# A change to a kernel

A Trainium2 kernel in raw Bass. Each change is traced through the code before it is run; then its result is given, and at the end why.

## The inputs

From the reference program:

~~~python
D_MODEL = 1024
BATCH = 1
SEQ = 512
DEPTH = 1
CHUNK = 64
Q_BLOCK = 128
HEAD_DIM = 64
FOX_HEADS = D_MODEL // 2 // HEAD_DIM
RWKV_HEADS = D_MODEL // 2 // HEAD_DIM
FOX_WIDTH = FOX_HEADS * HEAD_DIM
RWKV_WIDTH = RWKV_HEADS * HEAD_DIM
MIX_WIDTH = FOX_WIDTH + RWKV_WIDTH
DECAY_LORA = 64
AAA_LORA = 64
GATE_LORA = 160
D_FF = ((8 * D_MODEL // 3 + 255) // 256) * 256
NORM_EPS = 1e-6
LNX_EPS = 64e-5
FOX_COLS = 3 * FOX_WIDTH + FOX_HEADS
RWKV_COLS = 3 * RWKV_WIDTH + DECAY_LORA + AAA_LORA + GATE_LORA
W_IN_COLS = FOX_COLS + RWKV_COLS
HG_HEADS = 8
HG_DK = 128
HG_DV = 128
HG_CHUNK = 64
RET_HEADS = 4
RET_DK = 256
RET_DV = 512
RET_CHUNK = 128
ROPE_BASE = 10000.0
PEER_HEADS = 8
PEER_NKEYS = 128
PEER_N_EXPERTS = PEER_NKEYS * PEER_NKEYS
PEER_QDIM = 256
PEER_HALF = PEER_QDIM // 2
PEER_TOPK = 16
PEER_BLOCK = 128
IN_WIDTH = (2 * HG_HEADS * HG_DK + 2 * HG_HEADS * HG_DV + 2 * RET_HEADS * RET_DK
            + 2 * RET_HEADS * RET_DV + 2 * D_MODEL)
def setup_inputs(seed=0):
    out = dict(first_inputs(seed))
    for name, value in second_inputs(seed + 1).items():
        if name != "x":
            out[name + "_2"] = value
    return out
def setup_inputs(seed=0):
    import zlib
    import numpy as np
    out = dict(_drawn_inputs(seed))
    spreads = {}
    factors = {'rwkv_w_up': 8.0,
     'rwkv_ln_w': 2.92,
     'rwkv_ln_b': 2.941,
     'ffn_norm_post': 3.296,
     'norm_mix_w_2': 3.634,
     'hg_norm_w_2': 22.739,
     'norm_ffn_w_2': 29.352,
     'final_norm_w_2': 7.695}
    for name, (base, spread) in spreads.items():
        noise = np.random.default_rng([zlib.crc32(name.encode()), seed]).standard_normal(out[name].shape)
        drawn = base * np.exp(spread * noise) if base else spread * noise
        out[name] = __import__('jax').numpy.asarray(drawn.astype(out[name].dtype))
    for name, factor in factors.items():
        out[name] = (out[name] * factor).astype(out[name].dtype)
    return out
~~~

## The kernel

This version passes the check below. Parts that the changes do not touch are left out, as marked.

~~~python
from contextlib import ExitStack
import numpy as np
import concourse.bass as bass
from concourse import mybir
ALU = mybir.AluOpType
ACT = mybir.ActivationFunctionType
AX = mybir.AxisListType
F32 = mybir.dt.float32
F32R = mybir.dt.float32r
U32 = mybir.dt.uint32
P = 128
T = 512
D = 1024
KD = D // P
# ... lines 15 to 20 left out
KF = FF // P
HG_H, HG_D = 8, 128
# ... lines 23 to 33 left out
N_FOX = 13
N_RW = 14
B_FOX = 0
B_RW = B_FOX + N_FOX
B_WOUT = B_RW + N_RW
B_FFN = B_WOUT + KD
B_DOWN = B_FFN + 2 * KF
B_HG = B_DOWN + 3 * KD
B_RET = B_HG + 4 * HG_H
# ... lines 43 to 71 left out
        self.eng, self.sem, self.n, self.loop = eng, sem, 0, 0
    def go(self, ins):
        self.n += 1
        ins.then_inc(self.sem, 1)
    def sync(self):
        self.eng.wait_ge(self.sem, self.n + self.loop)
# ... lines 78 to 86 left out
def build(nc, xt, par_d, cst_d, sel_d, rot_d, rmask_d, small_d, keys_d, wstream, gates_d, hidden_d, out):
    with ExitStack() as ctx:
        def sb(name, shape, dt=F32):
            return ctx.enter_context(nc.sbuf_tensor(name, shape, dt))
        def sem(name):
            return ctx.enter_context(nc.semaphore(name))
# ... lines 93 to 114 left out
        bank = [ctx.enter_context(nc.psum_tensor(f"bank{b}", [P, 512], F32)) for b in range(8)]
        stat = sb("stat", [P, 96])
        roots = sb("roots", [P, 2, TT * 8])
        lbt = sb("lbt", [P, 4, 8])
        dch = sb("dch", [P, 6, 4 * NCH])
        def tile(i):
            return arena[:, i, :]
        def cc(name):
            a, w = CCOL[name]
            return cst[:, a:a + w]
# ... lines 125 to 153 left out
        sq_ready, sum_ready, root_ready = sem("squares_ready"), sem("sums_ready"), sem("root_ready")
        sq_used = sem("squares_used")
# ... lines 156 to 158 left out
        lb_ready = sem("lower_bound")
# ... lines 160 to 175 left out
        ft_ready, ft_out, fo_ready, fo_out = sem("fox_pT_psum"), sem("fox_pT"), sem("fox_out_psum"), sem("fox_out")
        rw_inv, rw_inv_out = sem("rwkv_inverse_roots"), sem("rwkv_roots_spread")
# ... lines 178 to 183 stand in the diff
        gst = [sem("gates_stored0"), sem("gates_stored1")]
        hst = [sem("hidden_stored0"), sem("hidden_stored1")]
# ... lines 186 to 189 left out
        def xr(k):
            return xres[:, k, :]
# ... lines 192 to 207 left out
        HS = [[42, 41, 40, 43, 44, 45, 46, 47], [70, 49, 48, 71, 72, 73, 74, 50]]
        ORW = 66
# ... lines 210 to 215 stand in the diff
        ROW1, ROW1_SQ, ROW1_INV, ROW_T = 70, 69, 74, 71
        MS = [40, 41, 42, 43, 44, 45, 46, 47]
        GND, GNS, GNR = 40, 44, 70
        HGT = dict(F=16, LF=17, K=18, CU=19, CC=20, EP=21, EM=22, I=23, G=24, Q=25, KD=26, QD=27, IT=28, KT=29,
# ... lines 220 to 225 stand in the diff
        PST, PBIG, PTT = 48, 20, 28
        UT = 72
# ... lines 228 to 251 left out
        def _(pe):
# ... lines 253 to 262 left out
            def three(out_, n, k, x, start, stop):
                wh, wl = ring_hi[:, n % RING, k * P:(k + 1) * P], ring_lo[:, n % RING, k * P:(k + 1) * P]
                pe.matmul(out_, wh, x[0], start=start, stop=False, skip_group_check=True)
                pe.matmul(out_, wh, x[1], start=False, stop=False, skip_group_check=True)
                return pe.matmul(out_, wl, x[0], start=False, stop=stop, skip_group_check=True)
            def keep_clock(b, count):
                r = B_WOUT % RING
                for _ in range(count):
                    pe.matmul(bank[b][:, :], ring_hi[:, r, 0:P], ring_hi[:, r, 0:T], start=True, stop=True, skip_group_check=True)
# ... lines 272 to 284 left out
            def norm_sum(i, k):
                pe.wait_ge(sq_ready, KD * i + k + 1)
# ... lines 287 to 292 stand in the diff
            def xs_chunks(u):
# ... lines 294 to 302 stand in the diff
                for k in range(KD):
                    mm = three(bank[n % 2][:, :], n, k, XS[k], k == 0, k == KD - 1)
                mm.then_inc(block_used, 1)
            q = N_FOX + N_RW
            def rw_quarter(i):
                n, part = N_FOX + 2 + i // 4, i % 4
# ... lines 309 to 315 left out
            for s in range(TT):
                pe.wait_ge(evac, N_FOX)
                for m in range(NPAIR):
                    tr = pe.transpose(bank[4 + s][:, m * P:(m + 1) * P], tile(VF0 + m)[:, s * P:(s + 1) * P], cc("ident"))
# ... lines 320 to 322 left out
            pe.wait_ge(evac, N_FOX + 2)
# ... lines 324 to 335 left out
            def chunks(dst, l, r):
                for j in range(2):
                    for c in range(NCH):
                        g, p = c // 2, c % 2
                        mm = pe.matmul(quad(dst, p, j, g), quad(l, p, j, g), quad(r, p, j, g), start=True, stop=True,
                                       skip_group_check=True)
                return mm
            units = [(h, t) for h in range(8) for t in range(TT)]
            def fox_scores(u):
# ... lines 345 to 356 left out
                pe.matmul(b[:, 0:n], tile(Q0 + m)[rows, t * P:(t + 1) * P], tile(K0 + m)[rows, 0:n],
                          start=True, stop=False, skip_group_check=True)
                sel = selr[32:40, h // 4, (h % 4) * P:(h % 4 + 1) * P]
                for part in range(2):
                    pe.matmul(b[:, 0:n], sel, cumr[32:40, part, 0:n], start=False, stop=False, skip_group_check=True)
                pe.matmul(b[:, t * P:n], maskr[:, 0, 0:P], maskr[:, 0, P:2 * P], start=False, stop=True,
                          skip_group_check=True).then_inc(fs_ready, 1)
            def fox_out(u):
# ... lines 365 to 369 left out
                if u < N_RW - 2:
                    rw_quarter(4 * u)
# ... lines 372 to 378 stand in the diff
                    pe.wait_ge(ft_out, u)
                for s in range(t + 1):
                    tr = pe.transpose(bt[:, s * P:(s + 1) * P], tile(PR[u % 3])[:, s * P:(s + 1) * P], cc("ident"))
                tr.then_inc(ft_ready, 1)
                if u < N_RW - 2:
                    rw_quarter(4 * u + 2)
                    rw_quarter(4 * u + 3)
            def fox_values(u):
# ... lines 387 to 392 left out
                for s in range(t + 1):
                    mm = pe.matmul(bo[e * HD:(e + 1) * HD, t * P:(t + 1) * P], tile(VT0 + s)[:, h * HD:(h + 1) * HD],
                                   tile(PT0 + u % 2)[:, s * P:(s + 1) * P], start=(s == 0), stop=(s == t),
                                   skip_group_check=True)
                mm.then_inc(fo_ready, 1)
            def head_sums(b, m, src):
                for t in range(TT):
                    mm = pe.matmul(bank[b][:, t * 8 + 2 * m:t * 8 + 2 * m + 2], src[:, t * P:(t + 1) * P],
                                   cc("bones").rearrange("p (e d) -> p e d", e=2)[:, :, 0], start=True, stop=True,
                                   skip_group_check=True)
# ... lines 403 to 407 left out
            def rw_prepare(u):
# ... lines 409 to 426 left out
                if u in (17, 21, 25, 29):
# ... lines 428 to 430 left out
                    pe.matmul(bank[1][:, :], cc("bones"), tile(RKR), start=True, stop=True).then_inc(rw_pe, 1)
# ... lines 432 to 596 left out
            for m in range(NPAIR):
                pe.wait_ge(rw_act, ba + m + 1)
                pe.matmul(bank[4 + m][:, :], cc("bmean"), tile(YY + m), start=True, stop=True).then_inc(rw_pe, 1)
# ... lines 600 to 604 left out
            def w_out_block(b):
                n, part = B_WOUT + b, b // 2 % 2
# ... lines 607 to 622 left out
                spread(GNR, m, 4 + m).then_inc(rw_inv_out, 1)
            w_out_block(1)
# ... lines 625 to 632 stand in the diff
                ready(B_FFN + j)
            for k in range(KD):
                pe.wait_ge(xs_ready, 2 * KD + k + 1)
                if k == KD - 1:
                    norm_sum(2, k)
                for j in range(3):
                    mm = three(bank[(q + j) % NBANK][:, :], B_FFN + j, k, XS[k], k == 0, k == KD - 1)
                    if k == KD - 1:
                        mm.then_inc(block_used, 1)
                if k < KD - 1:
                    norm_sum(2, k)
            product(q + 3, [(B_FFN + 3, KD)], XS)
            with pe.Fori(1, KF // 2) as i:
                for j in range(4):
                    product(q + j, [(B_FFN + j, KD)], XS, i, 4, 4)
            q += 2 * KF
            pe.wait_ge(ffn_pair, KF + 2)
            for k in range(KD):
# ... lines 651 to 659 stand in the diff
                for j in range(3):
                    product(q + j, [(B_HG + j, KD)], XS, h, 4, 4, xs_chunks(3) if j == 0 else None)
                pe.wait_ge(evac, h * 4 + q + 2)
                for g in range(TT):
                    tr = pe.transpose(bank[4][:, g * P:(g + 1) * P], tile(H_["I"])[:, g * P:(g + 1) * P], cc("ident"))
                tr.then_inc(hg_pe, 1)
                pe.wait_ge(hg_dve, h * 6 + 4)
                for g in range(TT):
                    tr = pe.transpose(bank[5][:, g * P:(g + 1) * P], tile(H_["KD"])[:, g * P:(g + 1) * P], cc("ident"))
                tr.then_inc(hg_pe, 1)
                for g in range(TT):
                    cols = slice(g * P, (g + 1) * P)
                    mm = pe.matmul(bank[6][:, cols], tile(H_["KD"])[:, cols], tile(H_["QD"])[:, cols],
                                   start=True, stop=True, skip_group_check=True)
                mm.then_inc(hg_pe, 1)
                pe.wait_ge(hg_act, h * 6 + 4)
                for c in range(NCH - 1):
                    rows = slice((c % 2) * C, (c % 2 + 1) * C)
                    mm = pe.matmul(bank[4 + c % 2][:, (c // 2) * P:(c // 2 + 1) * P], v4(tile(H_["KT"]))[rows, c // 2, :],
                                   v4(tile(H_["IT"]))[rows, c // 2, :], start=True, stop=True, skip_group_check=True)
# ... lines 680 to 682 left out
                for g in range(TT):
                    cols = slice(g * P, (g + 1) * P)
                    pe.matmul(bank[7][:, cols], v4(tile(H_["IT"]))[:, g, :], tile(H_["AM"])[:, cols],
                              start=True, stop=False, skip_group_check=True)
# ... lines 687 to 692 left out
                pe.matmul(bank[6][:, :], cc("ones"), tile(H_["SQ"]), start=True, stop=True).then_inc(hg_pe, 1)
            q += 4 * HG_H
            R_ = RTT
            with pe.Fori(0, RET_H) as h:
                for j in range(8):
                    product(q + j, [(B_RET + j, KD)], XS, h, 12, 12)
                def v_by_token(s):
                    if s >= 2:
                        pe.wait_ge(rt_act, h * 9 + s - 1)
                    else:
                        pe.wait_ge(evac, h * 12 + q + 8)
                    for j in range(4):
                        tr = pe.transpose(bank[4 + 3 * (s % 2)][:, j * P:(j + 1) * P], tile(R_["VF"] + j)[:, s * P:(s + 1) * P],
                                          cc("ident"))
                    tr.then_inc(rt_pe, 1)
                def scores(s):
# ... lines 709 to 714 left out
                    for j in range(2):
                        mm = pe.matmul(b[:, 0:n], tile(R_["KR"] + j)[:, s * P:(s + 1) * P], tile(R_["QR"] + j)[:, s * P:T],
                                       start=(j == 0), stop=(j == 1))
                    mm.then_inc(rt_pe, 1)
# ... lines 719 to 726 left out
                for j in range(4):
                    product(q + 8 + j, [(B_RET + 8 + j, KD)], XS, h, 12, 12)
                    if j == 0:
                        pe.wait_ge(rt_dve, h * 12 + 1 + 8)
# ... lines 731 to 745 stand in the diff
                product(q, [(n, KD)], XS)
                product(q + 1, [(n + 1, KD)], XS)
                product(q + 2, [(n + 2, KD)], OHL[:8], chunk_wait=(lambda c: pe.wait_ge(o_ready, c + 1)) if k == 0 else None)
                product(q + 3, [(n + 3, KD), (n + 4, KD)], OHL[8:],
                        chunk_wait=(lambda c: pe.wait_ge(o_ready, 8 + c + 1)) if k == 0 else None)
                q += 4
# ... lines 752 to 764 stand in the diff
            for t in range(TT):
                for n in range(16):
                    if t and n % 4 == 0:
                        pe.wait_ge(tk_act, 4 * (t - 1) + n // 4 + 1)
                    mm = pe.matmul(bank[4 + n // 4][:, (n % 4) * P:(n % 4 + 1) * P], tile(PQ + n)[:, t * P:(t + 1) * P],
                                   keys[:, n * P:(n + 1) * P], start=True, stop=True, skip_group_check=True)
# ... lines 771 to 773 left out
            with pe.Fori(0, TT) as t:
# ... lines 775 to 778 left out
                for j in range(3):
                    tr = pe.transpose(bank[4][:, j * P:(j + 1) * P], pairs[:, j, :], cc("ident"))
# ... lines 781 to 784 left out
            pe.sem_inc(oh_pe, NHOT)
            with pe.Fori(0, NTG // 2) as i:
                for b in range(2 * NU_GATES):
                    product(q + b, [(n + b, KD)], XS, i, 2 * NU_GATES, 2 * NU_GATES)
                    for u in (2 * b, 2 * b + 1):
                        pe.wait_ge(oh_dve, i * 16 + u + 1)
                        pe.wait_ge(oh_act, i * 16 + u + 1)
                        for j in range(4):
                            dst = bank[5 + u % 2][:, j * P:(j + 1) * P]
                            pe.matmul(dst, oneH[:, u % NHOT, j, :], oneB[:, u % NHOT, j, :], start=True, stop=False,
                                      skip_group_check=True)
                            mm = pe.matmul(dst, oneL[:, u % NHOT, j, :], oneB[:, u % NHOT, j, :], start=False, stop=True,
                                           skip_group_check=True)
# ... lines 798 to 825 left out
            norm_sums(6, KD)
        @block.scalar
        def _(act):
            st = Steps(act, act_s)
            def A(out_, in_, f, **kw):
                return act.activation(out_, in_, f, **kw)
# ... lines 832 to 836 left out
            act.dma_start(arena[:, SMALL:SMALL + 3, :], small_d).then_inc(in_small, 16)
# ... lines 838 to 848 stand in the diff
            def norm_squares(i, src, first_wait):
                for k in range(KD):
                    first_wait(k)
                    norm_square(i, k, src)
                norm_root(i)
            def xs_hi(src, wait):
                for k in range(KD):
                    wait(k)
                    A(XS[k][0], src(k), ACT.Copy).then_inc(hi_ready, 1)
            def norm_hi(i, count):
                xs_hi(lambda k: tile(NORM[i][2] + k % 2), lambda k: act.wait_ge(scaled, count + k + 1))
            def dense(n, it=0, per=0):
                r = n % RING
                act.wait_ge(loaded[r], it * (4 * per) + 16 * (n // RING + 1))
                A(ring_hi[:, r, :], ring[:, r, :], ACT.Copy).then_inc(dense_hi, 1)
# ... lines 864 to 866 left out
            for k in range(KD):
                act.wait_ge(in_x[k // 2], 16)
                A(XS[k][0], xr(k), ACT.Copy, scale=pp("attn_pre", k)).then_inc(hi_ready, 1)
            dense(1)
# ... lines 871 to 878 stand in the diff
            st(A(z, z, ACT.Exp, scale=-1.0))
            A(z, z, ACT.Ln, bias=1.0).then_inc(fc_ln, 1)
            for n in range(N_FOX, N_FOX + 4):
                dense(n)
            q = N_FOX + N_RW
# ... lines 884 to 917 left out
            def rw_prepare(u):
                if u < N_RW:
                    dense(N_FOX + 4 + u)
                if u == 12:
                    act.wait_ge(shifted, 11)
                    for m in range(NPAIR):
                        A(tile(DT4[m]), tile(RK + m), ACT.Square, scale=pp("k_k", m)).then_inc(rw_act, 1)
# ... lines 925 to 931 left out
                if u in (14, 20, 24, 28):
# ... lines 933 to 939 left out
                    A(dch[:, 0, m * NCH:(m + 1) * NCH], ch(tile(EL[3]))[:, :, MID], ACT.Exp, scale=-E_HALF).then_inc(exp_ready, 1)
# ... lines 941 to 982 left out
            for m in range(NPAIR):
                act.wait_ge(rw_dve, bd + m + 1)
                A(tile(GNS + m), tile(GND + m), ACT.Square).then_inc(rw_act, 1)
# ... lines 986 to 992 left out
            for k in range(KD):
                if k == 2:
                    dense(B_WOUT + 6)
                if k == 4:
                    dense(B_WOUT + 7)
                    dense(B_FFN)
                    dense(B_FFN + 1)
                if k == 6:
                    dense(B_FFN + 2)
                act.wait_ge(block_used, B_WOUT + 4 * (k // 4) + 2 + k % 4 // 2 + 1)
                A(tile(MO[1] + k), bank[q % NBANK][:, :], ACT.Copy).then_inc(evac, 1)
                q += 1
                act.wait_ge(evac, q)
                norm_square(1, k, lambda k: tile(MO[1] + k))
            act.wait_ge(sum_ready, 2)
            A(tile(ROW1), bank[SUMS[1]][:, :], ACT.Sqrt, scale=1.0 / D, bias=pp("eps")).then_inc(root_ready, 1)
            for k in range(KD):
                act.wait_ge(resid_ready, k + 1)
                A(XS[k][0], xr(k), ACT.Copy, scale=pp("ffn_pre", k)).then_inc(hi_ready, 1)
                if k >= 2:
                    act.wait_ge(sq_used, (KD - 1) * 2 + k - 1)
                A(tile(NORM[2][0] + k % 2), xr(k), ACT.Square).then_inc(sq_ready, 1)
                if k == 4:
                    dense(B_FFN + 3)
            act.wait_ge(root_arg, 1)
            A(tile(NORM[2][0]), tile(ROW1_SQ), ACT.Sqrt, scale=1.0 / D).then_inc(root_ready, 1)
            with act.Fori(0, KF // 2) as i:
                for j in range(2):
                    act.wait_ge(evac, i * 4 + (q + 2 * j + 1))
                    A(gu[:, 2 * j, :], gu[:, 2 * j, :], ACT.Silu).then_inc(ffn_silu, 1)
                    dense(B_FFN + 2 * j + 4, i, 4)
# ... lines 1024 to 1029 stand in the diff
                    if b:
                        dense(B_DOWN + b + 3)
                A(tile(MO[3] + k), bank[q % NBANK][:, :], ACT.Copy).then_inc(evac, 1)
                q += 1
                act.wait_ge(evac, q)
                norm_square(3, k, lambda k: tile(MO[3] + k))
            norm_root(3)
            norm_squares(4, xr, lambda k: act.wait_ge(resid_ready, KD + k + 1))
# ... lines 1038 to 1045 stand in the diff
                A(tile(H_["F"]), bank[q % NBANK][:, :], ACT.Sigmoid).then_inc(evac, 1)
                dense(B_HG + 3, h, 4)
# ... lines 1048 to 1050 left out
                A(dch[:, 4, 0:NCH], ch(tile(H_["CU"]))[:, :, MID], ACT.Exp).then_inc(hg_exp, 1)
                A(tile(H_["EP"]), tile(H_["CC"]), ACT.Exp).then_inc(hg_exp, 1)
                A(tile(H_["EM"]), tile(H_["CC"]), ACT.Exp, scale=-1.0).then_inc(hg_act, 1)
# ... lines 1054 to 1067 left out
                A(tile(H_["SQ"]), bank[7][:, :], ACT.Square).then_inc(hg_act, 1)
# ... lines 1069 to 1071 left out
            R_ = RTT
            act.wait_ge(hg_dve, 6 * HG_H + 1)
            with act.Fori(0, RET_H) as h:
                for j in range(8):
                    act.wait_ge(block_used, h * 12 + B_RET + j + 1)
                    if j == 0:
                        act.wait_ge(rt_dve, h * 12 + 1)
# ... lines 1079 to 1096 stand in the diff
                if k == 9:
                    act.wait_ge(rt_dve, 12 * RET_H + 1)
# ... lines 1099 to 1118 left out
            for k in range(KD):
# ... lines 1120 to 1123 left out
                A(XG[k][0], xr(k), ACT.Copy, scale=pp("ffn_norm", k)).then_inc(xg_hi, 1)
# ... lines 1125 to 1128 left out
            for k in range(2 * PEER_H - 1):
                act.wait_ge(block_used, B_PQ + k + 1)
                dense(B_PQ + k + 3)
                if k < KD:
                    act.wait_ge(scaled, KD + k + 1)
                    A(XS[k][0], tile(NORM[5][2] + k % 2), ACT.Copy).then_inc(hi_ready, 1)
# ... lines 1135 to 1146 left out
            for x in hst + gst:
                act.sem_inc(x, 16)
            with act.Fori(0, TT) as t:
                for j in range(NU_ROUTE):
                    dense(B_U + j + 2, t, NU_ROUTE)
                    gelu(B_U + j, q + j, j, t, NU_ROUTE)
                    if j == NU_ROUTE - 4:
                        act.wait_ge(tk_sub, t + 1)
                        A(bestv[:, :, :], bestv[:, :, :], ACT.Exp).then_inc(tk_exp, 1)
# ... lines 1156 to 1165 left out
            act.sem_inc(oh_act, 2)
            act.sem_inc(u_hi, LEAD)
# ... lines 1168 to 1236 left out
            norm_squares(6, xr, lambda k: act.wait_ge(resid_ready, 3 * KD + k + 1))
# ... lines 1238 to 1252 left out
        def _(ve):
            st = Steps(ve, dve_s)
            TSM, TTN, STT, CP = ve.tensor_scalar, ve.tensor_tensor, ve.scalar_tensor_tensor, ve.tensor_copy
# ... lines 1256 to 1261 stand in the diff
                ve.wait_ge(root_used, i + 1)
            def norm_add(i, gain, src):
                norm_root(i)
                st.go(STT(src(0), src(0), pp(gain, 0), tile(NORM[i][1]), ALU.mult, ALU.mult))
                for k in range(KD):
                    st.sync()
                    if k + 1 < KD:
                        st.go(STT(src(k + 1), src(k + 1), pp(gain, k + 1), tile(NORM[i][1]), ALU.mult, ALU.mult))
                    TTN(xr(k), xr(k), src(k), ALU.add).then_inc(resid_ready, 1)
            def norm_scale(i, gain, u, count):
                norm_root(i)
                dst = lambda k: tile(NORM[i][2] + k % 2)
                for k in range(KD + 1):
                    if k < KD:
                        if k >= 2:
                            ve.wait_ge(xs_ready, KD * u + k - 1)
                        STT(dst(k), xr(k), pp(gain, k), tile(NORM[i][1]), ALU.mult, ALU.mult).then_inc(scaled, 1)
# ... lines 1279 to 1281 left out
            def dense(n, it=0, per=0):
                r = n % RING
                ve.wait_ge(dense_hi, it * per + n)
                TTN(ring_lo[:, r, :], ring[:, r, :], ring_hi[:, r, :].bitcast(F32), ALU.subtract).then_inc(dense_lo, 1)
            ve.wait_ge(first_hi, 1)
            TTN(ring_lo[:, 0, :], ring[:, 0, :], ring_hi[:, 0, :].bitcast(F32), ALU.subtract).then_inc(w_split, 1)
            ve.wait_ge(in_par, 16)
            for k in range(KD):
# ... lines 1290 to 1298 stand in the diff
            dests = [GFT, LAT, GL] + [RR + i for i in range(4)] + [RK + i for i in range(4)] + [RV + i for i in range(4)]
            def shift(n, i):
                raw, d = tile(RAW + n % 2), tile(DTMP)
                mu = pp("mu", i)
                normed(n, raw, bank[n % NBANK if n < N_FOX else n % 2])
                ve.wait_ge(evac, n + 1)
                st.go(TTN(d[:, 1:T], raw[:, 0:T - 1], raw[:, 1:T], ALU.subtract))
                st(TSM(d[:, 0:1], raw[:, 0:1], -1.0, None, ALU.mult))
                STT(tile(dests[i]), d, mu, raw, ALU.mult, ALU.add).then_inc(shifted, 1)
# ... lines 1308 to 1314 stand in the diff
            st(TSM(z, tile(GFT)[32:40, :], par[32:40, PCOL["f_bias"]:PCOL["f_bias"] + 1], None, ALU.add))
# ... lines 1316 to 1323 left out
            st(ve.tensor_tensor_scan(tile(GFT)[32:40, :], cst[32:40, CCOL["ones"][0]:CCOL["ones"][0] + 1].to_broadcast([8, T]), z,
                                     0.0, ALU.mult, ALU.add))
            for n in range(11, N_FOX):
# ... lines 1327 to 1330 left out
            st.go(CP(maskr[:, 0, 0:P], cc("ident")))
            st.go(CP(maskr[:, 0, P:2 * P], cc("neg")))
            for a, b in (("strict", "incl_T"), ("strict_T", "ident")):
                st(CP(cc(a)[HD:P, 0:C], cc(a)[HD:P, C:P]))
                st.go(CP(cc(a)[0:HD, C:P], cc(b)[0:HD, 0:C]))
                st.go(CP(cc(a)[HD:P, C:P], cc(b)[HD:P, C:P]))
# ... lines 1337 to 1414 left out
            for r in range(2):
                pb = 30 + RW_PE * r
                for s in range(2):
# ... lines 1418 to 1431 left out
                    TTN(ch(tile(hs[4])), ch(tile(hs[2])), mask8("strict_T", 1), ALU.add).then_inc(rw_dve, 1)
                for lev in range(5):
# ... lines 1434 to 1438 left out
                    for s in range(2):
# ... lines 1440 to 1442 left out
                        TTN(tile(hs[4 + b]), bank[b0 + 2][:, :], tile(hs[4 + a]), ALU.add).then_inc(rw_dve, 1)
# ... lines 1444 to 1472 left out
            for m in range(NPAIR):
                st(STT(tile(BON + m), tile(BON + m), pp("ln_b", m), tile(RG + m), ALU.add, ALU.mult))
# ... lines 1475 to 1489 left out
            for m in range(NPAIR):
                ve.wait_ge(rw_inv_out, NPAIR + m + 1)
                st(TTN(tile(YY + m), tile(YY + m), bank[4 + m][:, :], ALU.mult))
                TTN(tile(ORW + m), tile(YY + m), tile(BON + m), ALU.add).then_inc(rw_dve, 1)
# ... lines 1494 to 1503 stand in the diff
                if k < KD:
                    STT(xr(k), tile(MO[1] + k), pp("attn_post", k), tile(ROW_T + k % 2), ALU.mult, ALU.add).then_inc(resid_ready, 1)
                if k + 1 < KD:
                    st.go(TTN(tile(ROW_T + (k + 1) % 2), xr(k + 1), tile(ROW1), ALU.mult))
                if k:
                    ve.wait_ge(hi_ready, 2 * KD + k)
                    STT(XS[k - 1][1], xr(k - 1), pp("ffn_pre", k - 1), XS[k - 1][0].bitcast(F32), ALU.mult, ALU.subtract
                        ).then_inc(xs_ready, 1)
                st.sync()
                if k == 6:
                    dense(B_FFN + 3)
            st.go(TTN(tile(ROW1_SQ), tile(ROW1), tile(ROW1), ALU.mult))
            ve.reciprocal(tile(ROW1_INV), tile(ROW1)).then_inc(root_used, 1)
            ve.wait_ge(sum_ready, 3)
            st.sync()
            STT(tile(ROW1_SQ), tile(ROW1_SQ), 1e-6 * D, bank[SUMS[2]][:, :], ALU.mult, ALU.add).then_inc(root_arg, 1)
            norm_root(2)
            ve.sem_inc(ffn_pair, 2)
            q = N_FOX + N_RW + KD
            with ve.Fori(0, KF // 2) as i:
                st.enter(i, 4, KF // 2)
                for j in range(2):
                    for part in range(2):
                        b = 2 * j + part
                        ve.wait_ge(block_used, i * 4 + (B_FFN + b + 1))
                        TTN(gu[:, b, :], bank[(q + b) % NBANK][:, :], tile(NORM[2][1]), ALU.mult).then_inc(evac, 1)
                        if part == 0:
                            dense(B_FFN + 2 * j + 4, i, 4)
# ... lines 1532 to 1537 left out
                    st(CP(hi, gu[:, 4 + j, :]))
                    TTN(lo, gu[:, 4 + j, :], hi.bitcast(F32), ALU.subtract).then_inc(ffn_pair, 1)
# ... lines 1540 to 1553 stand in the diff
            ve.wait_ge(lb_ready, 2)
            st(TTN(lbt[:, 2, :], lbt[:, 1, :], lbt[:, 2, :], ALU.add))
            st(ve.reciprocal(lbt[:, 2, :], lbt[:, 2, :]))
# ... lines 1557 to 1562 stand in the diff
            with ve.Fori(0, HG_H) as h:
                st.enter(h, 18, HG_H)
                ve.wait_ge(evac, h * 4 + q + 1)
                lb, lb1 = lbt[:, 0, bass.ds(h, 1)], lbt[:, 1, bass.ds(h, 1)]
                TSM(tile(H_["F"]), tile(H_["F"]), lb1, lb, ALU.mult, ALU.add).then_inc(hg_dve, 1)
                ve.wait_ge(hg_dve, h * 6 + 2)
                st.go(TSM(tile(H_["K"]), tile(H_["F"]), -1.0, 1.0, ALU.mult, ALU.add))
                ve.wait_ge(hg_act, h * 6 + 1)
                st(ve.tensor_tensor_scan(tile(H_["CU"]), cc("reset"), tile(H_["LF"]), 0.0, ALU.mult, ALU.add))
# ... lines 1572 to 1575 left out
                st.go(TTN(tile(H_["KD"]), tile(H_["K"]), tile(H_["EM"]), ALU.mult))
# ... lines 1577 to 1583 left out
                for c in range(NCH - 1):
                    kv = bank[4 + c % 2][:, (c // 2) * P:(c // 2 + 1) * P]
                    src = kv
                    if c:
                        st(TTN(tile(H_["X"])[:, 0:P], kv, H_["S"](c), ALU.add))
                        src = tile(H_["X"])[:, 0:P]
# ... lines 1590 to 1606 left out
            R_ = RTT
            ve.wait_ge(in_rot, 32)
            ve.sem_inc(rt_dve, 1)
            with ve.Fori(0, RET_H) as h:
                st.enter(h, 13, RET_H)
                cos, sin = tile(R_["COS"]), tile(R_["COS"] + 1)
                for k, (src, dst) in enumerate((("Q", "QR"), ("K", "KR"))):
                    x1, x2 = tile(R_[src]), tile(R_[src] + 1)
                    sc = 1.0 if k == 0 else RET_DK ** -0.5
                    dense(B_RET + 2 * k + 3, h, 12)
                    ve.wait_ge(evac, h * 12 + q + 2 * k + 2)
                    st.go(STT(tile(R_["T"]), x1, sc, cos, ALU.mult, ALU.mult))
                    st.go(STT(tile(R_["T"] + 1), x2, sc, sin, ALU.mult, ALU.mult))
                    st.go(STT(tile(R_["T"] + 2), x1, sc, sin, ALU.mult, ALU.mult))
                    st(STT(tile(R_["T"] + 3), x2, sc, cos, ALU.mult, ALU.mult))
                    TTN(tile(R_[dst]), tile(R_["T"]), tile(R_["T"] + 1), ALU.subtract).then_inc(rt_dve, 1)
                    TTN(tile(R_[dst] + 1), tile(R_["T"] + 2), tile(R_["T"] + 3), ALU.add).then_inc(rt_dve, 1)
                    ve.wait_ge(rt_dve, h * 12 + 2 * k + 3)
                    dense(B_RET + 2 * k + 4, h, 12)
                for b in range(7, 10):
# ... lines 1627 to 1637 stand in the diff
                    o = arena[:, bass.ds(h * 4 + (ORET + j), 1), :].rearrange("p a t -> p (a t)")
                    st(TTN(o, o, tile(R_["R2"]), ALU.mult))
                    ve.wait_ge(evac, h * 12 + q + 8 + j + 1)
                    TTN(o, o, tile(R_["G"] + j), ALU.mult).then_inc(rt_dve, 1)
# ... lines 1642 to 1647 left out
            for k in range(KD):
# ... lines 1649 to 1657 left out
                TTN(tile(MRG + k), tile(MRG + k), tile(MGT), ALU.add).then_inc(mg_dve, 1)
            xs_lo(4, lambda k: tile(MRG + k), KD - 1)
            for k in range(KD):
                ve.wait_ge(evac, q + 1)
                q += 1
                TTN(xr(k), xr(k), tile(WO2 + k), ALU.add).then_inc(resid_ready, 1)
# ... lines 1664 to 1669 stand in the diff
                ve.wait_ge(block_used, B_PQ + k + 1)
                TTN(tile(PQ + k), bank[q % NBANK][:, :], tile(NORM[5][1]), ALU.mult).then_inc(evac, 1)
# ... lines 1672 to 1674 left out
                if k < KD:
                    if k >= 2:
                        ve.wait_ge(xs_ready, 5 * KD + k - 1)
                    STT(query_in(k), xr(k), pp("ffn_norm", k), tile(NORM[5][1]), ALU.mult, ALU.mult).then_inc(scaled, 1)
# ... lines 1679 to 1788 left out
            for k in range(KD):
                ve.wait_ge(block_used, N_BLOCKS - 4 + k // 4 * 4)
                TTN(xr(k), xr(k), bank[k][:, :], ALU.add).then_inc(resid_ready, 1)
            norm_root(6)
            for k in range(KD):
                STT(tile(OUT + k), xr(k), pp("final_norm", k), tile(NORM[6][1]), ALU.mult, ALU.mult).then_inc(out_ready, 1)
# ... lines 1795 to 1889 left out
~~~

## The check

Each version is built for the chip and then run in the instruction-level simulator with its race detector on. The run must end, and the outputs must be finite and agree with the reference within bounds. A version can fail by a data race, a semaphore race, a deadlock, NaN or inf, wrong values, a read of memory that it has not written, or a refusal by the build. The simulator fills memory that was never written with NaN and refuses most reads of bytes that still belong to an earlier tile. The race detector takes semaphore waits and drains, with what follows from them, as order. Queue order serves between TensorE's matmuls and transposes, except in the row-tile case below; on another engine it does not order a compute instruction's write after an earlier compute instruction's read, whatever the distance. It also counts as data races, when nothing orders them, two engines on one PSUM bank and 32-partition quadrant, reads included; two matmuls from different row tiles of one tiling mode into one bank and quadrant; and two Pool instructions in which different Q7 cores both read or both write the same 16 partitions, the cores being counted from each operand's start partition. A wait on an engine's compute instruction covers its earlier compute instructions. Most reads of SBUF or PSUM bytes last written under another tensor's name are refused, padding included.

## Change 1, to the kernel above

~~~diff
--- before.py
+++ after.py
@@ -178,6 +178,7 @@
         rw_pe, rw_act, rw_dve = sem("rwkv_products"), sem("rwkv_act"), sem("rwkv_dve")
         hg_pe, hg_act, hg_dve = sem("hg_products"), sem("hg_act"), sem("hg_dve")
         rt_pe, rt_act, rt_dve = sem("ret_products"), sem("ret_act"), sem("ret_dve")
+        rt_sum = sem("ret_squares_added")
         mg_dve = sem("merged")
         tk_pe, tk_act, tk_dve = sem("route_products"), sem("route_act"), sem("route_dve")
         oh_dve, oh_pe, oh_act = sem("onehots"), sem("gate_psum"), sem("gate_tokens")
@@ -210,6 +211,7 @@
         SMALL, SELT = 72, 70
         PT0, PR, SB = 66, (68, 69, 72), (4, 5, 7)
         NORM = [(60, 65, None), (66, 68, 69), (66, 68, 16), (16, 18, 19), (16, 18, 19), (16, 18, 19), (32, 34, 35)]
+        ACC = {0: 62, 1: 73, 3: 20, 5: 20}
         SUMS = [4, 4, 4, 4, 4, 4, 0]
         MO = [None, 24, None, 66]
         YY = 36
@@ -220,6 +222,7 @@
                    AM=30, SQ=31, RT=32, R2=33, X=34, S=lambda c: tile(35 + c // 4)[:, (c % 4) * P:(c % 4 + 1) * P])
         OHG, ORET = 51, 59
         RTT = dict(Q=16, K=18, VF=20, QR=24, KR=26, VT=28, AM=32, T=32, SQ=36, RT=37, R2=38, G=39, COS=43, MASK=45)
+        SQ2 = 49
         MRG, MGT = 16, 24
         WO2 = 27
         PQ, PSUB = 32, 28
@@ -287,6 +290,10 @@
                 mm = pe.matmul(bank[SUMS[i]][:, :], cc("ones"), tile(NORM[i][0] + k % 2), start=(k == 0), stop=(k == KD - 1),
                                skip_group_check=True)
                 mm.then_inc(sq_used if k < KD - 1 else sum_ready, 1)
+            def added_sum(i):
+                pe.wait_ge(sq_used, (KD - 1) * (i + 1))
+                pe.matmul(bank[SUMS[i]][:, :], cc("ones"), tile(ACC[i]), start=True, stop=True,
+                          skip_group_check=True).then_inc(sum_ready, 1)
             def norm_sums(i, parts):
                 for k in range(parts):
                     norm_sum(i, k)
@@ -294,9 +301,9 @@
                 return lambda k: pe.wait_ge(xs_ready, KD * u + k + 1)
             for n in range(N_FOX):
                 product(n, [(n, KD)], XS, chunk_wait=xs_chunks(0) if n == 0 else None)
-                if n == 0:
+                if n == 1:
                     pe.wait_ge(in_cst, 16)
-                    norm_sums(0, KD)
+                    added_sum(0)
             for n in (N_FOX, N_FOX + 1):
                 pe.wait_ge(evac, n - 1)
                 ready(n)
@@ -372,7 +379,7 @@
                     rw_quarter(4 * u + 1)
                 if u == N_RW - 2:
                     ready(B_WOUT)
-                if u > N_RW - 2 and u % 8 and u not in (19, 20, 23, 27, 28):
+                if u > N_RW - 2 and u % 8:
                     keep_clock(2 + (m + 1) % 2, 1)
                 pe.wait_ge(fnorm, u + 1)
                 if u:
@@ -625,8 +632,7 @@
             bp, bd, ba = bp + 8, bd + 8, ba + 8
             for b in range(2, KD):
                 w_out_block(b)
-                for k in {4: (0, 1), 5: (2, 3), 7: (4, 5, 6, 7)}.get(b, ()):
-                    norm_sum(1, k)
+            added_sum(1)
             q += KD
             for j in range(3):
                 pe.wait_ge(evac, q + j - NBANK + 1)
@@ -651,9 +657,7 @@
                 n = B_DOWN + 3 * k
                 product(q, [(n, 8), (n + 1, 8), (n + 2, KF - 16)], HID)
                 q += 1
-                if k:
-                    norm_sum(3, k - 1)
-            norm_sum(3, KD - 1)
+            added_sum(3)
             norm_sums(4, KD)
             H_ = HGT
             with pe.Fori(0, HG_H) as h:
@@ -731,15 +735,14 @@
                         pe.wait_ge(rt_act, h * 9 + 4)
                     else:
                         pe.wait_ge(rt_act, h * 9 + 4 + j)
-                        pe.matmul(bank[4][:, :], cc("ones"), tile(R_["SQ"]), start=(j == 1), stop=False).then_inc(rt_pe, 1)
                     for t in range(TT):
                         for s in range(t + 1):
                             mm = pe.matmul(bank[7][:, t * P:(t + 1) * P], tile(R_["VT"] + s)[:, j * P:(j + 1) * P],
                                            tile(R_["AM"] + s)[:, (t - s) * P:(t - s + 1) * P], start=(s == 0), stop=(s == t),
                                            skip_group_check=True)
                     mm.then_inc(rt_pe, 1)
-                pe.wait_ge(rt_act, h * 9 + 8)
-                pe.matmul(bank[4][:, :], cc("ones"), tile(R_["SQ"]), start=False, stop=True).then_inc(rt_pe, 1)
+                pe.wait_ge(rt_sum, h * 4 + 4)
+                pe.matmul(bank[4][:, :], cc("ones"), tile(R_["SQ"]), start=True, stop=True).then_inc(rt_pe, 1)
             q += 12 * RET_H
             for k in range(KD):
                 n = B_MERGE + 5 * k
@@ -752,13 +755,11 @@
             for k in range(KD):
                 product(q, [(B_WOUT2 + k, KD)], XS, chunk_wait=xs_chunks(4) if k == 0 else None)
                 q += 1
-                if k:
-                    norm_sum(5, k - 1)
             for k in range(2 * PEER_H):
                 product(q, [(B_PQ + k, KD)], XG, chunk_wait=(lambda c: pe.wait_ge(xg_ready, c + 1)) if k == 0 else None)
                 q += 1
                 if k == 0:
-                    norm_sum(5, KD - 1)
+                    added_sum(5)
             pe.wait_ge(evac, q)
             pe.wait_ge(in_keys, 16)
             keys = arena[:, PSUB:PSUB + 4, :].rearrange("p a b -> p (a b)")
@@ -838,11 +839,12 @@
             act.dma_start(arena[32:40, SELT:SELT + 2, :].rearrange("p a b -> p (a b)"), sel_d).then_inc(in_small, 16)
             act.wait_ge(in_par, 16)
             def norm_square(i, k, src):
-                if k >= 2:
-                    act.wait_ge(sq_used, (KD - 1) * i + k - 1)
-                elif i:
+                added = i in ACC
+                if k >= 2 + added:
+                    act.wait_ge(sq_used, (KD - 1) * i + k - 1 - added)
+                elif i and k < 2:
                     act.wait_ge(root_used, i)
-                A(tile(NORM[i][0] + k % 2), src(k), ACT.Square).then_inc(sq_ready, 1)
+                A(tile(ACC[i] if added and k == 0 else NORM[i][0] + k % 2), src(k), ACT.Square).then_inc(sq_ready, 1)
             def norm_root(i):
                 act.wait_ge(sum_ready, i + 1)
                 A(tile(NORM[i][0]), bank[SUMS[i]][:, :], ACT.Sqrt, scale=1.0 / D, bias=pp("eps")).then_inc(root_ready, 1)
@@ -871,8 +873,9 @@
             dense(2)
             for k in range(KD):
                 norm_square(0, k, xr)
+            dense(3)
             norm_root(0)
-            for n in range(3, N_FOX):
+            for n in range(4, N_FOX):
                 dense(n)
             act.wait_ge(fc_z, 1)
             z = arena[32:40, FZ + 1, :]
@@ -1024,6 +1027,8 @@
                     dense(B_FFN + 2 * j + 5, i, 4)
             q += 2 * KF
             act.wait_ge(ffn_pair, KF + 2)
+            act.wait_ge(lb_ready, 1)
+            A(lbt[:, 1:3, :], lbt[:, 1:3, :], ACT.Exp).then_inc(lb_ready, 1)
             for k in range(KD):
                 for b in range(3 * k, 3 * k + 3):
                     act.wait_ge(block_used, B_DOWN + b + 1)
@@ -1038,8 +1043,6 @@
             H_ = HGT
             act.dma_start(arena[:, RTT["COS"]:RTT["COS"] + 2, :], rot_d).then_inc(in_rot, 16)
             act.dma_start(arena[:, RTT["MASK"]:RTT["MASK"] + 4, :], rmask_d).then_inc(in_rot, 16)
-            act.wait_ge(lb_ready, 1)
-            A(lbt[:, 1:3, :], lbt[:, 1:3, :], ACT.Exp).then_inc(lb_ready, 1)
             norm_hi(4, 0)
             with act.Fori(0, HG_H) as h:
                 act.wait_ge(block_used, h * 4 + B_HG + 1)
@@ -1079,18 +1082,20 @@
                     A(tile(R_["Q"] + j), bank[(q + j) % NBANK][:, :], ACT.Copy).then_inc(evac, 1)
                     dense(B_RET + j + 3, h, 12)
                 for s in range(TT):
-                    act.wait_ge(rt_pe, h * 16 + (3, 4, 7, 8)[s])
+                    act.wait_ge(rt_pe, h * 13 + (3, 4, 7, 8)[s])
                     A(tile(R_["VT"] + s), bank[4 + 3 * (s % 2)][:, :], ACT.Copy).then_inc(rt_act, 1)
                 st.enter(h, 4, RET_H)
                 for j in range(4):
                     act.wait_ge(block_used, h * 12 + B_RET + 8 + j + 1)
                     A(tile(R_["G"] + j), bank[(q + 8 + j) % NBANK][:, :], ACT.Silu).then_inc(evac, 1)
                     dense(B_RET + 8 + j + 3, h, 12)
-                    act.wait_ge(rt_pe, h * 16 + 8 + 2 * j + 1)
+                    act.wait_ge(rt_pe, h * 13 + 8 + j + 1)
                     st.go(A(arena[:, bass.ds(h * 4 + (ORET + j), 1), :].rearrange("p a t -> p (a t)"), bank[7][:, :], ACT.Copy))
-                    A(tile(R_["SQ"]), bank[7][:, :], ACT.Square).then_inc(rt_act, 1)
+                    if j >= 2:
+                        act.wait_ge(rt_sum, h * 4 + j)
+                    A(tile(R_["SQ"] if j == 0 else SQ2 + j % 2), bank[7][:, :], ACT.Square).then_inc(rt_act, 1)
                 st.leave()
-                act.wait_ge(rt_pe, h * 16 + 16)
+                act.wait_ge(rt_pe, h * 13 + 13)
                 A(tile(R_["RT"]), bank[4][:, :], ACT.Sqrt, scale=1.0 / RET_DV, bias=pp("eps")).then_inc(rt_act, 1)
             q += 12 * RET_H
             for k in range(24):
@@ -1256,6 +1261,11 @@
             def xs_lo(u, src, k, done=None):
                 ve.wait_ge(hi_ready, KD * u + k + 1)
                 TTN(XS[k][1], src(k), XS[k][0].bitcast(F32), ALU.subtract).then_inc(xs_ready, 1)
+            def add_square(i, k):
+                ve.wait_ge(sq_ready, KD * i + k + 1)
+                if k > 1:
+                    ve.wait_ge(sq_used, (KD - 1) * i + k - 1)
+                TTN(tile(ACC[i]), tile(ACC[i]), tile(NORM[i][0] + k % 2), ALU.add).then_inc(sq_used, 1)
             def norm_root(i):
                 ve.wait_ge(root_ready, i + 1)
                 ve.reciprocal(tile(NORM[i][1]), tile(NORM[i][0])).then_inc(root_used, 1)
@@ -1290,9 +1300,12 @@
                 ve.wait_ge(hi_ready, k + 1)
                 STT(XS[k][1], xr(k), pp("attn_pre", k), XS[k][0].bitcast(F32), ALU.mult, ALU.subtract).then_inc(xs_ready, 1)
             dense(1)
+            dense(2)
+            for k in range(1, KD):
+                add_square(0, k)
+            dense(3)
             ve.wait_ge(in_cst, 16)
             norm_root(0)
-            dense(2)
             def normed(n, out_, b):
                 ve.wait_ge(block_used, n + 1)
                 TTN(out_, b[:, :], tile(NORM[0][1]), ALU.mult).then_inc(evac, 1)
@@ -1308,7 +1321,8 @@
                 ve.wait_ge(shifted, i + 1)
             for n in range(8):
                 normed(n, tile(Q0 + n), bank[n % NBANK])
-                dense(n + 3)
+                if n:
+                    dense(n + 3)
             shift(8, 0)
             dense(11)
             z, a = arena[32:40, FZ, :], arena[32:40, FZ + 1, :]
@@ -1494,10 +1508,18 @@
                 if m:
                     xs_lo(1, lambda k: tile(ORW + k - 4), 4 + m - 1)
             xs_lo(1, lambda k: tile(ORW + k - 4), KD - 1)
-            for n in range(B_WOUT + 4, B_FFN):
+            for n in range(B_WOUT + 4, B_FFN - 1):
                 dense(n)
-            for b in range(3):
-                dense(B_FFN + b)
+            for k in range(1, 4):
+                add_square(1, k)
+            dense(B_FFN - 1)
+            dense(B_FFN)
+            dense(B_FFN + 1)
+            add_square(1, 4)
+            add_square(1, 5)
+            dense(B_FFN + 2)
+            add_square(1, 6)
+            add_square(1, 7)
             ve.wait_ge(root_ready, 2)
             st(TTN(tile(ROW_T), xr(0), tile(ROW1), ALU.mult))
             for k in range(KD + 1):
@@ -1540,14 +1562,6 @@
                     dense(B_FFN + 2 * j + 5, i, 4)
                 st.leave()
             q += 2 * KF
-            for b in range(1, 3 * KD):
-                dense(B_DOWN + b + 3)
-                if b % 3 == 0:
-                    st.go(TTN(xr(b // 3), xr(b // 3), tile(ROW1_INV), ALU.mult))
-                if b == 1:
-                    st.go(TTN(xr(0), xr(0), tile(ROW1_INV), ALU.mult))
-            st.sync()
-            norm_add(3, "ffn_post", lambda k: tile(MO[3] + k))
             st(TTN(lbt[:, 0, :], par[:, PCOL["lb0"]:PCOL["lb0"] + 8], par[:, PCOL["lb1"]:PCOL["lb1"] + 8], ALU.max))
             st(TTN(lbt[:, 1, :], par[:, PCOL["lb0"]:PCOL["lb0"] + 8], lbt[:, 0, :], ALU.subtract))
             TTN(lbt[:, 2, :], par[:, PCOL["lb1"]:PCOL["lb1"] + 8], lbt[:, 0, :], ALU.subtract).then_inc(lb_ready, 1)
@@ -1557,6 +1571,17 @@
             st(TTN(lbt[:, 0, :], lbt[:, 1, :], lbt[:, 2, :], ALU.mult))
             TSM(lbt[:, 1, :], lbt[:, 0, :], -1.0, 1.0, ALU.mult, ALU.add).then_inc(hg_dve, 1)
             ve.wait_ge(hg_dve, 1)
+            for b in range(1, 3 * KD):
+                dense(B_DOWN + b + 3)
+                if b % 3 == 1 and b > 4:
+                    add_square(3, (b - 4) // 3)
+                if b % 3 == 0:
+                    st.go(TTN(xr(b // 3), xr(b // 3), tile(ROW1_INV), ALU.mult))
+                if b == 1:
+                    st.go(TTN(xr(0), xr(0), tile(ROW1_INV), ALU.mult))
+            st.sync()
+            add_square(3, KD - 1)
+            norm_add(3, "ffn_post", lambda k: tile(MO[3] + k))
             norm_scale(4, "mix_norm", 3, 0)
             q += KD
             H_ = HGT
@@ -1627,11 +1652,18 @@
                     dense(B_RET + b, h, 12)
                 for s in range(TT):
                     n = T - s * P
-                    ve.wait_ge(rt_pe, h * 16 + (1, 2, 5, 6)[s])
+                    ve.wait_ge(rt_pe, h * 13 + (1, 2, 5, 6)[s])
                     TTN(tile(R_["AM"] + s)[:, 0:n], bank[5 + s % 2][:, 0:n],
                         arena[:, bass.ds(h + R_["MASK"], 1), 0:n].rearrange("p a t -> p (a t)"), ALU.mult).then_inc(rt_dve, 1)
-                for b in range(10, 15):
-                    dense(B_RET + b, h, 12)
+                for j in range(4):
+                    dense(B_RET + 10 + j, h, 12)
+                    ve.wait_ge(rt_act, h * 9 + 5 + j)
+                    if j:
+                        ve.wait_ge(rt_sum, h * 4 + j)
+                        TTN(tile(R_["SQ"]), tile(R_["SQ"]), tile(SQ2 + j % 2), ALU.add).then_inc(rt_sum, 1)
+                    else:
+                        ve.sem_inc(rt_sum, 1)
+                dense(B_RET + 14, h, 12)
                 ve.wait_ge(rt_act, h * 9 + 9)
                 st(ve.reciprocal(tile(R_["R2"]), tile(R_["RT"])))
                 for j in range(4):
@@ -1664,6 +1696,9 @@
                 ve.wait_ge(xg_hi, k + 1)
                 STT(XG[k][1], xr(k), pp("ffn_norm", k), XG[k][0].bitcast(F32), ALU.mult, ALU.subtract).then_inc(xg_ready, 1)
                 dense(B_WOUT2 + k + 3)
+                if k > 1:
+                    add_square(5, k - 1)
+            add_square(5, KD - 1)
             norm_root(5)
             query_in = lambda k: tile(NORM[5][2] + k % 2)
             for k in range(2 * PEER_H):
~~~

### Trace

1. Hunks in order.
- A new semaphore `rt_sum`; `ACC = {0: 62, 1: 73, 3: 20, 5: 20}`; `SQ2 = 49`, hence tiles 49 and 50.
- PE: `added_sum(i)` makes one ones-matmul into `bank[SUMS[i]]` (bank 4). Norm 0 calls it after product 1, norm 1 after the w_out blocks, norm 3 after the down blocks, norm 5 after the first B_PQ product.
- PE: `keep_clock` also runs at u = 19, 20, 23, 27, 28 (banks 2 and 3).
- PE retention: one ones-matmul per head instead of four.
- ACT: `norm_square` sends k=0 to `ACC[i]`; dense(3) moves; the lbt Exp moves up; `rt_pe` stride goes from 16 to 13; squares go to tiles 36, 50, 49, 50.
- DVE: `add_square`, with calls for norms 0, 1, 3, 5; dense moves at the start; lbt moves before the down loop; the retention add loop.

2. Is `sq_used` still 7 per norm? `add_square` increments for k=1..7, which is 7. Norms 2, 4 and 6 keep PE's 7 for k<7. The bases for norms 0..6 are therefore 0, 7, 14, 21, 28, 35, 42, and `added_sum(i)` waits for 7(i+1). `sum_ready` still gets one increment per norm. Each norm's squares come after the previous root, so two engines never increment `sq_used` over the same span. The counts agree.

3. Are the two square slots protected? For an added norm, k=0 goes to ACC, k=1 to slot 1, k=2 to slot 0 with no new wait, and k=3 to slot 1 with a wait for 7i+1.
- At k=2 slot 0 has not yet been used in this norm. Its earlier use is covered by the `root_used` wait of k=0 on the same queue, since `elif i and k < 2` covers both first squares.
- k=3 needs add 1, the reader of slot 1. k=4 waits for 7i+2, which is add 2, the reader of slot 0. k=7 waits for 7i+5, which is add 5.
- `add_square` k=2 waits for `sq_used` 7i+1, its own earlier write of ACC. For k=1, `sq_ready` 8i+2 covers ACT's earlier write of ACC.
- `norm_root` writes slot 0 after `sum_ready`, which follows the PE's wait for all adds. That closes the last read.

4. Does norm 0's startup order lock up? ACT does dense(1), dense(2), squares 0..7, dense(3), root. DVE does dense(1), dense(2), adds 1..7, dense(3), root.
- Square 3 needs add 1, which needs square 1 and dense(2); both are earlier on ACT.
- PE needs dense 1 for product 1, then adds 1..7 for `added_sum(0)`.
- dense(3) depends at most on ring space freed by product 0, which PE runs earlier.
- Later, n=0 does no dense and n=1..7 do dense(4)..dense(10), where n=0..7 did 3..10. Nothing is skipped or doubled.

5. Norm 1, by hand. ACT: squares 0, 1; dense W+6; squares 2, 3; dense W+7, F, F+1; squares 4, 5; dense F+2; squares 6, 7. DVE: dense W+4..W+6; adds 1..3; dense W+7, F, F+1; adds 4, 5; dense F+2; adds 6, 7.
- Square 3 needs add 1, reached after dense W+6, whose ACT half is earlier. Square 5 needs add 3, also reached.
- Square 6 waits on block W+8, so PE needs dense_lo W+7. DVE does it after add 3, which needs square 3, already issued. Square 7 needs add 5, which needs square 5.
- `added_sum(1)` comes after all blocks, so it holds up none of them. No cycle is found.

6. Tile 73 at norm 1: who used it? `HS[1]` includes 73 in the RWKV work. ACT's k=0 follows `block_used`, whose blocks need the ORW values and so the end of that work on DVE and PE. ROW_T is 71 and 72, ROW1 is 70 and ROW1_INV is 74, so 73 stays apart from them.

7. Norm 3. DVE adds at b=7, 10, 13, 16, 19, 22 are k=1..6, then 7 after the loop. At b=7, dense(B_DOWN+10) needs ACT's b=7, which follows square 1. ACT's square 3 comes after b=11 and needs add 1; square 7 comes after b=23 and needs add 5 at b=19. Each dense precedes the square that could block it.
Tile 20 at this point: the placement of `gu` and HID is left out. If it holds a gu temporary, ACT's `act.wait_ge(ffn_pair, KF + 2)` covers its last reader. A HID tile there would matter, but no printed line shows one.

8. The moved lbt code. DVE increments `lb_ready` to 1; ACT, after `ffn_pair`, waits 1, does Exp and makes it 2; DVE waits 2. DVE has finished its FFN loop by then, so ACT's `ffn_pair` wait can end. `hg_dve` reaches 1 earlier, while the loop waits printed need 2 or more. The order holds.

9. Norm 5. `ACC[5]` = 20 is also MRG+4 and `query_in` of odd k. ACT's and DVE's MRG reads precede `resid_ready`: `xs_lo` waits `hi_ready`, then the xr adds follow, so ACT's square comes after both. `query_in` writes 20 only after `norm_root(5)`, which follows PE's read through `sum_ready` and `root_ready`. DVE at iteration k≥2 adds k-1. ACT's square 3 needs add 1 of DVE iteration 2, which needs `xg_hi` 3 from ACT's iteration 2 and dense(B_WOUT2+5). ACT's dense there is left out, so that placement is not settled here.

10. Retention counts. `rt_pe` per head: 4 transposes, 4 scores, 4 value products, 1 sum = 13, and the printed waits use 13. `rt_act` stays 4+4+1=9; `rt_dve` stays 12; Steps stays 13 on DVE and 4 on ACT, since the adds do not use st. `rt_sum` is 4 per head: one `sem_inc` and three TTN.

11. Retention buffers and order, h=0 then h=1. ACT writes 36 (j=0), 50 (j=1), then 49 after `rt_sum` 2 and 50 after `rt_sum` 3; the latter covers add 1's read of 50. At h=1, j=0 and j=1 write 36 and 50 with no new wait, but ACT has passed `rt_pe` 13. PE issued that after `rt_sum` 4, so add 3 and PE's own read are done. At h=3 the same holds.
DVE's dense 10..13 pairs with ACT's dense 10 (earlier loop), 11 (j=0), 12 (j=1), 13 (j=2, before its `rt_sum` wait). PE's product 11 needs dense 11, after `rt_act` 5, which needs only value product 0. No cycle.
Could `ve.sem_inc` run ahead of a TTN? DVE has waited `rt_act` 9h+9 for the previous head by then, which follows all four counts.
The bank 4 sum is now one matmul with start and stop; bank 4's VT readers were awaited through `rt_act`. Value product j overwrites bank 7 only after `rt_act` 4+j. The PSUM page of the Trainium skill counts a shared bank and quadrant as a collision, and these waits keep the engines apart.

12. `keep_clock` at five more units. It writes bank 2+(m+1)%2. For u=19, 20, 23 that is the bank already written at 17, 18, 21, 22; for 27 and 28, the one of 25, 26, 29. Is another user live in it just at those units? The rest of `rw_prepare` is left out; its one printed bank is 1. The old pair's output had to be out by u%8 = 1 already. The ring slot B_WOUT was made ready at u=12. No printed line shows a conflict.

13. Weighing: counts, slot reuse and dense order all close. The riskiest new access is ACT's unwaited write of tile 50 at j=1 of the next head, closed by `act.wait_ge(rt_pe, h * 13 + 13)`. What stays open is the extra `keep_clock` units and the hidden owners of tiles 62 and 20; a race there would be the likeliest failure. The forecast is a pass.

Verdict before the run: it passes the check (chance of passing: 77 in 100).

### Result

The version passed the check. It also gave the right result on a Trainium2 chip.

## Why change 1 passed

A near version deadlocked:

~~~text
DeadlockException: Deadlock detected!
simulate(): machine quiescent with 48 timeline(s) still parked — deadlock:
  core 0 I-11181: parked on SemWait { wait: SyncWait { sync_type: semaphore, id: 131, ant_name: Some("dense_hi"), wait_mode: sem_ge_imm, wait_value: Some(247), wait_reg: None }, receive_overhead_ns: 35 }
  core 0 I-12112: parked on SemWait { wait: SyncWait { sync_type: semaphore, id: 131, ant_name: Some("dense_hi"), wait_mode: sem_ge_imm, wait_value: Some(34), wait_reg: None }, receive_overhead_ns: 7 }
[cut]
~~~

From that version to this one:

~~~diff
--- before.py
+++ after.py
@@ -1509,8 +1509,9 @@
                     xs_lo(1, lambda k: tile(ORW + k - 4), 4 + m - 1)
             xs_lo(1, lambda k: tile(ORW + k - 4), KD - 1)
-            for n in range(B_WOUT + 4, B_FFN):
+            for n in range(B_WOUT + 4, B_FFN - 1):
                 dense(n)
             for k in range(1, 4):
                 add_square(1, k)
+            dense(B_FFN - 1)
             dense(B_FFN)
             dense(B_FFN + 1)
~~~

The change could most easily have broken at norm 1, where ACT and DVE interleave weight splits with the new adds. On ACT, `dense(B_WOUT + 7)` is issued at k == 4, behind square 3. Square 3 waits for `sq_used` at 7 + 3 - 1 - 1 = 8, which only `add_square(1, 1)` supplies. DVE's `dense(n)` waits for `dense_hi` at n.

The near version ran DVE's dense through `B_FFN - 1` before any add. With B_WOUT = 13 + 14 = 27 and B_FFN = 35, its last block is 34. DVE then waits for the 34th `dense_hi`, ACT has it queued behind square 3, and square 3 waits for an add queued behind that DVE wait.

The message shows I-12112 parked on `dense_hi` with value 34, which fits that wait exactly. The part printed here does not show the `sq_used` side; that half follows from the code. The wait for 247 names a later block and likely only follows from the stall.

The line that keeps it right is `for n in range(B_WOUT + 4, B_FFN - 1):`, with `dense(B_FFN - 1)` after adds 1 to 3. Block 33's ACT half precedes square 2, so DVE reaches add 1. The rule comes from the code: each engine's stream runs in order, so a wait holds back every increment behind it.

The trace in hindsight. The forecast was right. Step 5 decided it: "Square 3 needs add 1, reached after dense W+6, whose ACT half is earlier" is exactly the order the near version broke. Step 3 is too broad where it says the `root_used` wait covers the earlier use of slot 0: norm 1's slot 0 is tile 66, which is also `ORW` and is written long after `root_used` reaches 1, so the cover there must come from ACT's `block_used` wait, which step 6 names. Step 13 names tile 50 as the riskiest access; the near run points to the norm 1 order of step 5 instead. Step 4's ring space, step 6's `w_out_block` body, step 7's owner of tile 20, step 9's ACT dense and step 12's bank users rest on left-out lines. For this run the pass settles the doubts on tiles 62 and 20, on norm 5's order and on the extra `keep_clock` units."}

To carry over. When one engine gains work that another engine's later instruction waits for, write the queues side by side, PE's too where a wait goes through it, and check that every wait ahead of the new work is met by something that an engine issues before it waits for that work.
